# A change to a kernel

A Trainium2 kernel in raw Bass. Each change is traced through the code before it is run; then its result is given, and at the end why.

## The inputs

From the reference program:

~~~python
D_MODEL = 1024
BATCH = 1
SEQ = 256
DEPTH = 2
N_A_LAYERS = DEPTH // 2
N_B_LAYERS = DEPTH - N_A_LAYERS
A_CHUNK = 128
A_GROUPS = 8
A_WIDTH = 2 * D_MODEL
A_GROUP_DIM = A_WIDTH // A_GROUPS
B_HEADS = 16
B_HEAD_DIM = D_MODEL // B_HEADS
B_BLOCK = 256
B_TOPK = 3
B_QCHUNK = 32
N_EXPERTS = 64
TOP_K = 8
N_GROUPS = 8
TOPK_GROUPS = 4
EXPERT_DIM = 256
SHARED_DIM = 256
ROUTED_SCALE = 2.5
MOE_ROW_BLOCK = 128
RMS_EPS = 1e-6
LN_EPS = 1e-5
NEG_INF = -1e30
POOL_GROUPS = 4
POOL_GROUP_DIM = 128
POOL_WIDTH = POOL_GROUPS * POOL_GROUP_DIM
POOL_WINDOWS = (2, 4, 8, 16)
LRU_HEADS = 10
LRU_HEAD_DIM = 128
LRU_WIDTH = LRU_HEADS * LRU_HEAD_DIM
CONV_WIDTH = 4
LRU_C = 8.0
D_FF = 2816
EPS = 1e-6
IN_WIDTH = POOL_WIDTH + 2 * LRU_WIDTH + 2 * D_MODEL
_drawn_inputs = setup_inputs
def setup_inputs(seed=0):
    out = dict(first_inputs(seed))
    for name, value in second_inputs(seed + 1).items():
        if name != "x":
            out[name + "_2"] = value
    return out
def setup_inputs(seed=0):
    import zlib
    import numpy as np
    out = dict(_drawn_inputs(seed))
    spreads = {}
    factors = {'norm_mix': 8.0,
     'norm_ffn': 2.809,
     'a_b_in': 8.0,
     'a_ln_g': 8.0,
     'a_ln_b': 8.0,
     'a_b_s': 8.0,
     'kv_norm': 8.0,
     'kv_ada_b': 8.0,
     'norm_ffn1_2': 4.689,
     'norm_mix_2': 3.841,
     'pool_b_2': 54.765,
     'conv_b_2': 3.251,
     'lru_b_a_2': 48.228,
     'lru_b_x_2': 24.067,
     'norm_ffn2_2': 5.632,
     'final_norm_2': 8.777}
    for name, (base, spread) in spreads.items():
        noise = np.random.default_rng([zlib.crc32(name.encode()), seed]).standard_normal(out[name].shape)
        drawn = base * np.exp(spread * noise) if base else spread * noise
        out[name] = __import__('jax').numpy.asarray(drawn.astype(out[name].dtype))
    for name, factor in factors.items():
        out[name] = (out[name] * factor).astype(out[name].dtype)
    return out
~~~

## The kernel

This version passes the check below. Parts that the changes do not touch are left out, as marked.

~~~python
import concourse.bass as bass
from concourse import mybir
from contextlib import ExitStack
F32 = mybir.dt.float32
F32R = mybir.dt.float32r
BF16 = mybir.dt.bfloat16
I32 = mybir.dt.int32
ALU = mybir.AluOpType
ACT = mybir.ActivationFunctionType
T = 256
D = 1024
KT = 8
# ... lines 13 to 15 left out
NEXP = 16
# ... lines 17 to 23 left out
class Line:
    def __init__(self, sem):
        self.sem, self.n, self.ops, self.seen, self.outer, self.regs = sem, 0, [], {}, [], {}
    def wait(self, *marks):
        for sem, value in marks:
            if self.seen.get(sem.name, 0) < value:
                self.seen[sem.name] = value
                self.ops.append(lambda e, sem=sem, value=value: e.wait_ge(sem, value))
    def do(self, make, *marks):
        self.wait(*marks)
        self.n += 1
        sem = self.sem
        self.ops.append(lambda e: make(e).then_inc(sem, 1))
        return (sem, self.n)
    def quiet(self, make, *marks):
        self.wait(*marks)
        self.ops.append(make)
# ... lines 41 to 45 left out
    def close_if(self):
        body, (self.ops, self.seen, n0, key, more_than) = self.ops, self.outer.pop()
        rise, sem = self.n - n0, self.sem
        def op(e):
# ... lines 50 to 52 left out
            with e.Else():
                e.drain()
                e.sem_inc(sem, rise)
# ... lines 56 to 59 left out
class Slot:
    def __init__(self, ap):
        self.ap, self.free = ap, ()
class Ring:
    def __init__(self, slots):
        self.slots, self.i = slots, 0
    def take(self):
        s = self.slots[self.i % len(self.slots)]
        self.i += 1
        return s
    def part(self, n):
        r = Ring([self.slots[(self.i + j) % len(self.slots)] for j in range(n)])
        self.i += n
        return r
class Unit:
    pass
class Piece:
    pass
def build(
    nc, x, c, ada_w, ada_b, norm_mix, norm_ffn, a_w_in, a_b_in, a_ln_g, a_ln_b, a_w_s, a_b_s,
    a_w_out, kv_norm, kv_ada_w, kv_ada_b, kv_w_k, kv_w_v, b_w_q, b_w_o, moe_router, moe_bias,
    moe_w_gate, moe_w_up, moe_w_down, sh_w_gate, sh_w_up, sh_w_down, final_norm, norm_ffn1_2,
    ffn1_w_up_2, ffn1_w_down_2, norm_mix_2, w_in_2, pool_w_2, pool_b_2, pool_scale_2,
    w_pool_up_2, conv_w_2, conv_b_2, lru_w_a_2, lru_b_a_2, lru_w_x_2, lru_b_x_2, lru_lambda_2,
    w_lru_up_2, w_out_2, norm_ffn2_2, ffn2_w_up_2, ffn2_w_down_2, final_norm_2, out,
):
    ctx = ExitStack()
    with ctx:
        def sb(name, shape, dt=F32):
            return ctx.enter_context(nc.sbuf_tensor(name, shape, dt))
        def sem(name):
            return ctx.enter_context(nc.semaphore(name))
        X = sb("X", [128, KT, T])
        TT = sb("TT", [128, 11, T])
        RS = sb("RS", [128, 2, T])
        rstd, spare = sb("rstd", [128, 4]), sb("spare", [128, 1])
        ident = sb("ident", [128, 128])
        negid = sb("negid", [128, 128], BF16)
        meanm = sb("meanm", [128, 128])
        ones = sb("ones", [128, 128])
        tri = sb("tri", [128, 128])
        stri = sb("stri", [128, 128])
        amask = sb("amask", [128, 256])
        slot0 = {4: sb("slot0", [128, 8]), 2: sb("slot0p", [128, 4])}
        sel4 = sb("sel4", [128, 4])
        eps6, eps5 = sb("eps6", [128, 1]), sb("eps5", [128, 1])
        rc16 = sb("rc16", [128, 4, 16])
        VC = sb("VC", [128, 4, 128])
        AC = sb("AC", [128, 112])
        GS = sb("GS", [128, 40])
        crep = sb("crep", [128, KT, 35])
        arow = sb("arow", [128, 2, T])
        rbias = sb("rbias", [128, 2, 64])
        sm = sb("sm", [128, 932])
        cnt, turn = sb("cnt", [1, 24], I32), sb("turn", [1, 64], I32)
        krow, kcol, ecol = sb("krow", [64, 64]), sb("kcol", [64, 1]), sb("ecol", [64, 1])
        dense = ExitStack()
        def sd(name, shape, dt=F32):
            return dense.enter_context(nc.sbuf_tensor(name, shape, dt))
        sd("raw", [128, NRAW * SLOT])
        PH = sd("PH", [128, 10240])
        whi, wlo = sd("whi", [128, NSPLIT, PIECE], F32R), sd("wlo", [128, NSPLIT, PIECE], F32R)
        hhi, hlo = sd("hhi", [128, KT, T], F32R), sd("hlo", [128, KT, T], F32R)
        HH, HL = sd("HH", [128, 22, T], F32R), sd("HL", [128, 22, T], F32R)
        dense.close()
        dense = ExitStack()
        sd("below", [128, 32768])
        HHf, HLf = sd("HHf", [128, 22, T]), sd("HLf", [128, 22, T])
        dense.close()
        dense = ExitStack()
        sd("below_y", [128, 37888])
        Yf = sd("Yf", [128, KT, T])
        dense.close()
        W = sb("W", [128, NEXP, SLOT])
        XT = sb("XT", [128, 3, 2, D], BF16)
        XG = sb("XG", [128, 2, KT, 128])
        Yhi, Ylo = sb("Yhi", [128, D], F32R), sb("Ylo", [128, D], F32R)
        SO = sb("SO", [128, 2, 2, 128], BF16)
        ST = sb("ST", [128, T], F32R)
        hT = sb("hT", [128, 2, 128])
        PW = sb("PW", [128, 2, T])
        posm, sel, posS = sb("posm", [128, 2, 64]), sb("sel", [128, 2, 64]), sb("posS", [128, 2, 64])
        perm, key, keyc = sb("perm", [64, 64]), sb("key", [64, 64]), sb("keyc", [64, 4])
        prT = sb("prT", [64, 2, T])
        shi, slo = sb("shi", [128, 2, T], F32R), sb("slo", [128, 2, T], F32R)
        wcol = sb("wcol", [128, 2])
        iota = sb("iota", [128, T])
        PS = [ctx.enter_context(nc.psum_tensor(f"ps{i}", [128, 512], F32)) for i in range(8)]
# ... lines 148 to 154 stand in the diff
            lin_banks = Ring(bank[0:4])
            tt = Ring([Slot(TT[:, i, :]) for i in range(11)])
            units, order = [], []
            pieces, nsplit, ntaken = [], [0], [0]
            raw_count, last_in, guards = [0] * (NEXP + NSIDE), [None] * (NEXP + NSIDE), [[] for _ in range(NEXP + NSIDE)]
            slots = [W[:, i, :] for i in range(NEXP)] + [
                t[:, k:k + 8, :].rearrange("p k t -> p (k t)") for k in (8, 0) for t in (HHf, HLf)]
            next_slot, next_two, hold, most_split = [0], [0], [0], [1 << 30]
            outs, lows_due, outs_rest = [], [], []
            split_free, holder, next_lane = [()] * NSPLIT, [None] * NSPLIT, [0]
            def mm(o, l, r, start, stop, *w, mark=False, skip=False):
                def make(e):
                    return e.matmul(o, l, r, start=start, stop=stop, skip_group_check=skip)
                return pe.do(make, *w) if mark else pe.quiet(make, *w)
            def mm3(o, wh, wl, xh, xl, start, stop, *w, mark=False, skip=False):
                mm(o, wh, xh, start, False, *w, skip=skip)
                mm(o, wh, xl, False, False, skip=skip)
                return mm(o, wl, xh, False, stop, mark=mark, skip=skip)
            def transpose(o, i, *w, mark=False, n=128):
                def make(e):
                    return e.transpose(o, i, ident[0:n, 0:n])
                return pe.do(make, *w) if mark else pe.quiet(make, *w)
            def A(o, i, f, *w, **kw):
                return act.do(lambda e: e.activation(o, i, f, **kw), *w)
            def tensor2(line, o, a, b, op, *w):
                return line.do(lambda e: e.tensor_tensor(o, a, b, op), *w)
            def scalar2(line, o, a, s1, op0, s2, op1, *w):
                if op1 is None:
                    return line.do(lambda e: e.tensor_scalar(o, a, s1, None, op0=op0), *w)
                return line.do(lambda e: e.tensor_scalar(o, a, s1, s2, op0=op0, op1=op1), *w)
            def stt(line, o, a, s, b, op0, op1, *w):
                return line.do(lambda e: e.scalar_tensor_tensor(o, a, s, b, op0, op1), *w)
            def copy(line, o, i, *w):
                return line.do(lambda e: e.tensor_copy(o, i), *w)
            def masked_max(o, a, b, top, *w):
                return dve.do(lambda e: e.tensor_tensor_reduce(o, a, b, 1.0, 0.0, ALU.mult, ALU.max, top), *w)
            def recip(o, i, *w):
                return dve.do(lambda e: e.reciprocal(o, i), *w)
            def split(hi, lo, f, fm, *w):
                mh = A(hi, f, ACT.Copy, fm, *w)
                ml = tensor2(dve, lo, f, hi, ALU.subtract, mh, fm, *w)
                return mh, ml
            def emit_split():
                p = holder[pieces[nsplit[0]].lane] = pieces[nsplit[0]]
                nsplit[0] += 1
                unit = p.unit
                ka, kb, ca, cb_ = p.part
                n = (kb - ka) * (cb_ - ca)
                src = unit.raw[:, ka:kb, ca:cb_]
                p.hi = whi[:, p.lane, 0:n].rearrange("p (k c) -> p k c", k=kb - ka)
                p.lo = wlo[:, p.lane, 0:n].rearrange("p (k c) -> p k c", k=kb - ka)
                p.mh = A(p.hi, src, ACT.Copy, unit.here, *split_free[p.lane])
                free = split_free[p.lane]
                def low():
                    p.ml = tensor2(dve, p.lo, src, p.hi, ALU.subtract, p.mh, unit.here, *free)
                    unit.free = (p.mh, p.ml)
                lows_due.append(low)
            def make_unit(spec):
                unit = Unit()
                srcs, parts, view, slot, lane = spec
                if lane is not None:
                    next_lane[0] = lane
                unit.free, unit.index = (), len(units)
                if view:
                    span = ()
                    while len(span) < slot:
                        span += TWOS[next_two[0] % len(TWOS)]
                        next_two[0] += 1
                    unit.slot = span[0]
                elif slot is not None:
                    unit.slot, span = slot, (slot,)
                    if slot < NRAW:
                        next_slot[0] = slot + 1
                else:
                    unit.slot = next_slot[0] % NRAW
                    next_slot[0] += 1
                    span = (unit.slot,)
                unit.before, unit.span = [last_in[i] for i in span], span
                unit.need = max([u.index for u in unit.before if u] + [units[-1].need if units else -1])
                for i in span:
# ... lines 235 to 237 left out
                if view:
                    unit.raw = [slots[i] for i in span]
                    unit.loads = list(zip(view(unit.raw), srcs))
                else:
                    k, c = sum(s.shape[1] for s in srcs), srcs[0].shape[2]
                    unit.raw = slots[unit.slot][:, 0:k * c].rearrange("p (k c) -> p k c", k=k)
# ... lines 244 to 248 left out
                for part in parts:
                    p = Piece()
                    p.unit, p.part, p.done, p.lane = unit, part, False, next_lane[0] % NSPLIT
# ... lines 252 to 262 left out
            def split_ahead(flush=True):
                while (nsplit[0] < min(ntaken[0] + AHEAD, len(pieces), most_split[0])
                       and (holder[pieces[nsplit[0]].lane] is None or holder[pieces[nsplit[0]].lane].done)
# ... lines 266 to 281 left out
            def guard(slots, mark):
                for i in slots:
# ... lines 284 to 286 left out
            def used(p, mark):
                split_free[p.lane], p.done = (mark,), True
# ... lines 289 to 350 left out
            BS = PH[:, 8704:9728].rearrange("p (g t) -> p g t", g=8)
# ... lines 352 to 354 left out
            sp.quiet(lambda e: e.dma_start(cin[0:8, :], c.rearrange("b (n p) -> (b n) p", p=128)).then_inc(s_c, 16))
# ... lines 356 to 379 left out
            vrow(1, "a_b_in", a_b_in); vrow(1, "kv_ada_b", kv_ada_b); vrow(1, "kv_norm", kv_norm)
# ... lines 381 to 394 left out
            for t in range(4):
                at, count, line = 0, 0, act if t == 0 else pool
                for ap, n in vec[t]:
                    line.wait(*([vz[t]] if vz[t] else []))
                    line.quiet(lambda e, t=t, at=at, n=n, ap=ap: e.dma_start(vstage[t][at:at + n, :], ap).then_inc(s_vec[t], 16))
# ... lines 400 to 410 left out
            pool.quiet(lambda e: e.dma_start(rbias[:, :, :].rearrange("p a b -> p (a b)"),
                                             moe_bias.rearrange("a b -> (a b)").partition_broadcast(128)).then_inc(s_rb, 16))
# ... lines 413 to 451 left out
            arows = Ring([Slot(arow[:, i, :]) for i in range(2)])
# ... lines 453 to 465 left out
            def ada_unit(w, vi, q, bias, slot=None, unit=None, load=False):
# ... lines 467 to 469 left out
                if q == 0:
                    if len(row_banks.slots) == 1:
# ... lines 472 to 480 left out
                def finish():
# ... lines 482 to 485 left out
                    ac_done[vi] = tensor2(dve, AC[:, vi * 8:vi * 8 + 8].rearrange("p (q h) -> p h q", h=2),
                                          rb.ap[:, 0:8].rearrange("p (h q) -> p h q", h=2),
                                          col(bias[0], bias[1], 8).rearrange("p (q h) -> p h q", h=2), ALU.add, mk, vc[0])
# ... lines 489 to 506 left out
            def norm_tile(k, mx, by=None):
                s, j = tt.take(), 32 * (k % 4)
                ms = A(s.ap, X[:, k, :], ACT.Square, mx, *s.free)
                def add():
# ... lines 511 to 516 left out
                norm_pending.append(add)
# ... lines 518 to 545 left out
            def modulated(xr, target, marks, ks=range(KT), between=None, ring=tt):
# ... lines 547 to 556 left out
                for k in ks:
# ... lines 558 to 561 left out
                    wait = (m1, *m_gs, *(free if t2 is None else t2.free))
                    if len(ks) > 2 and k in (3, 6):
                        mw = A(w, s.ap, ACT.Identity, *wait, scale=gs[:, k:k + 1], bias=sh[:, k:k + 1])
                    else:
                        mw = scalar2(dve, w, s.ap, gs[:, k:k + 1], ALU.mult, sh[:, k:k + 1], ALU.add, *wait)
# ... lines 567 to 571 left out
            def gs_of(i, scale, g, *w):
                return stt(dve, GS[:, i * 8:i * 8 + 8], scale, 1.0, g, ALU.add, ALU.mult, *w)
# ... lines 574 to 592 left out
            def moe(l, mx, gs, sh, m_gs, hh_free, h_free, first, early, gap, final):
# ... lines 594 to 619 left out
                done = []
                xt_marks = [None] * 4
                def token_rows(q, ready):
                    t, half, bk = q // 2, q % 2, row_bank[q]
                    for kk in range(4):
# ... lines 625 to 627 left out
                        pe.wait(*ready(half * 4 + kk), *bk.free)
                        xt_marks[q] = pe.do(make) if kk == 3 else pe.quiet(make)
                h_marks = [None] * KT
                ready = lambda k: h_marks[k]
                def products(k):
                    for p, o, bk in ((ru, rb.ap[0:64, 0:T], rb), (g0, sg_bank.ap[:, 0:T], sg_bank)):
                        done.append(mm3(o, p.hi[:, k, :], p.lo[:, k, :], xh(k), xl(k), k == 0, k == KT - 1,
# ... lines 635 to 641 left out
                m_router, m_g0 = done[-2:]
# ... lines 643 to 687 left out
                mch = tensor2(dve, ch, sc, rbias[:, l, :].unsqueeze(1).to_broadcast([128, 2, 64]), ALU.add, msc, (s_rb, 16))
# ... lines 689 to 691 left out
                m = tensor2(dve, gsc, tops[:, :, :, 0], tops[:, :, :, 1], ALU.add, m)
# ... lines 693 to 699 left out
                m = scalar2(dve, gm, gn, 1e30, ALU.mult, -1e30, ALU.add, m)
                m = tensor2(dve, grouped(cm), grouped(cm), wide(gm), ALU.add, m, mc)
# ... lines 702 to 707 left out
                m = dve.do(lambda e: e.tensor_reduce(ws, wr, mybir.AxisListType.X, ALU.add), m)
# ... lines 709 to 732 left out
                m1 = stt(dve, posm[:, :, :], pb.ap[:, 0:128].rearrange("p (t e) -> p t e", t=2), 1.0, sel[:, :, :], ALU.add, ALU.mult, m, *hh_free)
                mk = stt(dve, key[:, :], pb.ap[0:64, 128:192], 64.0, krow[:, :], ALU.mult, ALU.add, m_krow)
                mk1 = stt(dve, keyc[:, 0:1], pb.ap[0:64, 192:193], 64.0, kcol[:, :], ALU.mult, ALU.add, m_kcol)
# ... lines 736 to 749 left out
                mk = dve.do(lambda e: e.tensor_reduce(keyc[:, 1:2], key[:, :], mybir.AxisListType.X, ALU.add), mk)
# ... lines 751 to 923 left out
                for line in (pe, act, dve):
                    line.wait(m_cnt)
# ... lines 926 to 962 left out
                for n in range(KT):
                    m = stt(dve, X[:, n, :], bank[n // 2].ap[:, (n % 2) * T:(n % 2 + 1) * T], g2[:, n:n + 1], X[:, n, :],
                            ALU.mult, ALU.add, ms[n | 1], ac_done[l * 6 + 5])
# ... lines 966 to 973 left out
            wT = PH[:, o:o + 1024].rearrange("p (g t) -> p g t", g=8)
            RW = PH[:, o + 1024:o + 2048].rearrange("p (g t) -> p g t", g=8)
            V = PH[:, 0:4096].rearrange("p (t n) -> p t n", t=2)
            UR = Ring([Slot(PH[:, 4096 + i * T:4096 + (i + 1) * T]) for i in range(10)])
# ... lines 978 to 991 left out
                me = copy(dve, X[:, k, :], b.ap[:, 0:T], m)
                b.free = (me,)
                mx.append(me)
            xu.free = (m, m1)
            preload(ACT.Sqrt)
            m = A(rstd[:, 0:2], rstd[:, 2:4], ACT.Sqrt, m1, m_e6, scale=1.0 / D, bias=eps6[:, 0:1])
            m_root = recip(rstd[:, 2:4], rstd[:, 0:2], m)
            columns_of(0)
            marks, xr = [None] * KT, [None] * KT
            ready = lambda k: marks[k]
            v_banks, v_marks, v_pieces = [[lin_banks.take() for _ in range(2)] for _ in range(2)], [[None] * 2 for _ in range(2)], [None] * 2
            def v_tiles(u, ks):
                for k in ks:
                    if k % 4 == 0:
                        v_pieces[u] = piece(v_units[u], k // 4)
                    for t in range(2):
                        v_marks[u][t] = row_tile(v_pieces[u], v_banks[u], hhi, hlo, ready, t, k)
                    if k % 4 == 3:
                        used(v_pieces[u], v_marks[u][1])
            def both(ap):
                return ap.rearrange("p (v k) -> p v k", v=2)
            for q, (u_shift, u_scale) in enumerate(pairs):
                ks = (2 * q, 2 * q + 1)
                if q == 2:
                    v_tiles(0, (2, 3))
                rb = row_banks.take()
                ada_rows(u_shift, rb, 0, True, False)
                if q == 0:
                    R, mR = norm_rows(m_root)
                if q == 2:
                    v_tiles(1, (0, 1))
                if q == 3:
                    v_tiles(0, (4, 5))
                    v_tiles(1, (4, 5))
                m = ada_rows(u_scale, rb, 1, False, True)
                for k in ks:
                    s = tt.take()
                    xr[k] = (s, tensor2(dve, s.ap, X[:, k, :], R, ALU.mult, mR, mx[k], *s.free))
                row = arows.take()
                me = A(row.ap, rb.ap[:, 0:256], ACT.Copy, m, *row.free)
                for h in range(2):
                    m = mm(rb.ap[:, 2 * h:2 * h + 2], row.ap[:, h * 128:(h + 1) * 128], sel4[:, 0:2], True, True, me, m_sel, mark=h == 1, skip=True)
                row.free = (m,)
                m = tensor2(dve, both(AC[:, 0:16])[:, :, 2 * q:2 * q + 2], rb.ap[:, 0:4].rearrange("p (h v) -> p v h", v=2),
                            both(col("ada_b", 0, 16))[:, :, 2 * q:2 * q + 2], ALU.add, m, vc[0])
                rb.free = (m,)
                mg = stt(dve, GS[:, 2 * q:2 * q + 2], AC[:, 8 + 2 * q:10 + 2 * q], 1.0, col("norm_mix", 2 * q, 2), ALU.add, ALU.mult, m, vc[0])
                modulated(xr, (GS[:, 0:8], AC[:, 0:8], (m, mg), hhi, hlo, None, ()), marks, ks=ks)
                if q in (1, 2):
                    v_tiles(q - 1, (2 * q - 2, 2 * q - 1))
                if q < 2:
                    most_split[0] = 2 + 2 * q
                    split_ahead()
                    preload(ACT.Gelu_apprx_tanh)
                if q == 2:
                    m_slot, m_krow, m_kcol, m_neg, m_am, m_rc = late_constants()
                if q == 3:
                    most_split[0] = 1 << 30
                    split_ahead()
            v_tiles(0, (6, 7))
            v_tiles(1, (6, 7))
            fill = ada_steps(0, (2, 4, 3, 5)) + kv_steps + ada_steps(1, (1, 0, 2, 4, 3, 5))
            xh, xl = (lambda k: hhi[:, k, :]), (lambda k: hlo[:, k, :])
            def spatial_weights(step):
                if step == 0:
                    wu = take((a_w_s[0].rearrange("g t s -> t g s"),), slot=side.take())
                    for half in range(2):
                        b = lin_banks.take()
                        for g in range(4):
                            m = transpose(b.ap[:, g * 128:(g + 1) * 128], wu.raw[:, half * 4 + g, :], wu.here, m_id, *b.free, mark=g == 3)
                        mw[0] = tensor2(dve, wT[:, half * 4:half * 4 + 4, :], b.ap[:, :].rearrange("p (g t) -> p g t", g=4),
                                        tri[:, :].unsqueeze(1).to_broadcast([128, 4, 128]), ALU.mult, m, m_tri)
                        b.free = (mw[0],)
                    used_raw(wu, m)
                else:
                    for half in range(2):
                        b = lin_banks.take()
                        m = mm(b.ap[:, :], ones[:, :], wT[:, half * 4:half * 4 + 4, :].rearrange("p g t -> p (g t)"), True, True,
                               mw[0], m_ones, *b.free, mark=True)
                        mw[1] = A(RW[:, half * 4:half * 4 + 4, :], b.ap[:, :].rearrange("p (g t) -> p g t", g=4), ACT.Copy, m)
# ... lines 1072 to 1095 stand in the diff
                    mstat.append((t, i, vs, m2))
                    if len(mstat) > 2:
                        t_, i_, vs_, m_ = mstat.pop(0)
                        dve.do(lambda e, t_=t_, i_=i_, vs_=vs_: e.bn_stats(stats[:, t_, i_, :], vs_), m_)
                if i == 1:
                    for t in range(1, 4):
                        columns_of(t)
                if i in (2, 4):
                    spatial_weights(i - 2)
                if 0 < i < 7:
                    v_units.append(rows_unit(a_w_in[0], 2304 + i * 256))
                for _ in range((0, 2, 1, 1, 1, 1, 1, 1)[i]):
                    fill.pop(0)(side.take())
            for t_, i_, vs_, m_ in mstat:
                m = dve.do(lambda e, t_=t_, i_=i_, vs_=vs_: e.bn_stats(stats[:, t_, i_, :], vs_), m_)
            mv = sm[:, 96:100].rearrange("p (t s) -> p t s", t=2)
            sd = sm[:, 100:102]
            for t in range(2):
                m2 = dve.do(lambda e, t=t: e.bn_aggr(mv[:, t, :], stats[:, t, :, :].rearrange("p i s -> p (i s)")), m)
            ma = A(sd, mv[:, :, 1], ACT.Sqrt, m2, m_e5, bias=eps5[:, 0:1])
            m = recip(sd, sd, ma)
            m_v = [None] * 4
            def v_normal(q, m_sd=m):
                for t in range(2):
                    v = V[:, t, q * 512:(q + 1) * 512]
                    m_v[q] = scalar2(dve, v, v, mv[:, t, 0:1], ALU.subtract, sd[:, t:t + 1], ALU.mult, m_sd)
            hid = [None] * 16
            later = []
            def spatial():
                dt, us, mu = later.pop(0)
                g = dt // 2
                b = lin_banks.take()
                for cth in range(2):
                    m = mm(b.ap[:, cth * 128:(cth + 1) * 128], V[:, cth, dt * 128:(dt + 1) * 128], wT[:, g, :], True, True,
                           m_v[dt // 4], mw[0], *b.free, mark=cth == 1, skip=True)
                def out():
                    s, q = tt.take(), tt.take()
                    mq = stt(dve, q.ap[:, 0:128], RW[:, g, :], col("a_ln_b", dt), BS[:, g, :], ALU.mult, ALU.add, mw[1], (s_bs, 16), vc[0], *q.free)
                    m1 = stt(dve, s.ap.rearrange("p (c t) -> p c t", c=2), b.ap[:, 0:T].rearrange("p (c t) -> p c t", c=2),
                             col("a_ln_g", dt), q.ap[:, 0:128].unsqueeze(1).to_broadcast([128, 2, 128]), ALU.mult, ALU.add, m, mq, *s.free)
                    b.free, q.free = (m1,), (m1,)
                    m2 = tensor2(dve, us.ap, us.ap, s.ap, ALU.mult, m1, mu)
                    s.free = (m2,)
                    mh = A(HH[:, dt, :], us.ap, ACT.Copy, m2)
                    def low():
                        ml = tensor2(dve, HL[:, dt, :], us.ap, HH[:, dt, :], ALU.subtract, mh, m2)
                        us.free = (ml,)
                        hid[dt] = (mh, ml)
                    (outs if dt > 13 else outs_rest).append(low)
                outs.append(out)
            lin_banks = Ring([*bank[0:4], bank[5]])
            for i in range(8):
                def u_out(j, b, m, i=i):
                    us = UR.take()
                    mu = A(us.ap, b.ap[:, 0:T], ACT.Gelu_apprx_tanh, m, vc[0], *us.free, bias=col("a_b_in", 2 * i + j))
                    b.free = (mu,)
                    later.append((2 * i + j, us, mu))
                m_h = linear(a_w_in[0], i * 256, 256, xh, xl, ready, out=u_out)[-1][1]
                if i < 4:
                    outs_rest.append(lambda i=i: v_normal(i))
                for _ in range((0, 0, 2, 2, 2, 2, 3, 3)[i]):
                    spatial()
                fill.pop(0)(NEXP + i % 2 if i < 5 else None)
            def residual_linear(w, gate, mg, kt_ready, xin, xlo_, mx, between, ahead, late=0, mid=None, tick=None):
                new = [None] * KT
                for n in range(0, KT, 2):
                    def out(j, b, m, n=n):
                        k = n + j
                        new[k] = stt(dve, X[:, k, :], b.ap[:, 0:T], gate[:, k:k + 1], X[:, k, :], ALU.mult, ALU.add, m, mx[k], *mg)
                        b.free = (new[k],)
                        norm_tile(k, new[k])
                    m = linear(w, n * 128, 256, xin, xlo_, kt_ready, ahead=ahead, late=0 if n else late, mid=mid, tick=None if n else tick, out=out)[-1][1]
                    if n == KT - 2:
                        outs_flush()
                    between(n)
                    norm_flush(4)
                outs_flush()
                return new, m
            def ends(n, left, ahead):
                if n == 4:
# ... lines 1176 to 1243 left out
            KF = PH[:, 0:2048].rearrange("p (k t) -> p k t", k=KT)
            QF = PH[:, 2048:4096].rearrange("p (k t) -> p k t", k=KT)
            VT = PH[:, 4096:6144].rearrange("p (t n) -> p t n", t=2)
            m_k, m_q, m_vt = [None] * KT, [None] * KT, [None] * 4
            spc, spc2 = sm[:, 892:912], sm[:, 912:932]
            def softplus():
# ... lines 1250 to 1254 left out
                m1 = scalar2(dve, c_, b_, 2.0, ALU.add, None, None, m)
# ... lines 1256 to 1258 left out
                m = scalar2(dve, d_, c_, 1.0 / 19, ALU.mult, 1.0 / 17, ALU.add, m1)
                for n in (15, 13, 11, 9, 7, 5, 3, 1):
                    m = tensor2(dve, d_, d_, c_, ALU.mult, m)
                    m = scalar2(dve, d_, d_, 1.0 / n, ALU.add, None, None, m)
                m = tensor2(dve, d_, d_, b_, ALU.mult, m)
                m1 = scalar2(dve, a, lam, -1.0, ALU.mult, 0.0, ALU.max, m)
                m = stt(dve, a, d_, 2.0, a, ALU.mult, ALU.add, m1)
# ... lines 1266 to 1268 left out
            Sb = [Slot(PH[:, 6144 + i * 384:6144 + (i + 1) * 384]) for i in range(NP)]
            PT = [Slot(PH[:, 6144 + (NP + i) * 384:6144 + (NP + i + 1) * 384]) for i in range(NP)]
# ... lines 1271 to 1273 left out
            def scores(h):
                bs = [score_banks.take() for _ in range(2)]
                for q0, c0, n in ((0, 0, 128), (128, 128, 256)):
                    for j, b in enumerate(bs):
# ... lines 1278 to 1281 left out
            def exps(h):
                (b, m), S = hs[h], Sb[h % NP]
                m0 = dve.do(lambda e: e.tensor_tensor_reduce(S.ap[:, 0:128], b.ap[:, 0:128], amask[:, 128:256], 1.0, -3e38, ALU.add,
                                                             ALU.max, mxs[:, h, 0:1]), m, m_am, *S.free)
                m1 = dve.do(lambda e: e.tensor_tensor_reduce(S.ap[:, 128:384], b.ap[:, 128:384], amask[:, :], 1.0, -3e38, ALU.add,
# ... lines 1287 to 1435 left out
            def after(n, new):
                scaled((n, n + 1), new, lambda k: GS[:, k:k + 1], (m_gg,), False)
                if n == 6:
                    pe.wait(m_by)
# ... lines 1440 to 1444 left out
            def twice_sums():
                norm_flush()
                return PH, A(PH[:, 0:2 * T], st.ap, ACT.Copy, norm_last[0])
# ... lines 1448 to 1471 left out
            def residual2(w, factor, kt_ready, xin, xlo_, mx, gnext, free, late=0):
                new = [None] * KT
                preload(ACT.Sqrt)
                for n in range(0, KT, 2):
                    def out(j, b, m, n=n):
                        k = n + j
                        if factor is None:
                            new[k] = tensor2(dve, X[:, k, :], b.ap[:, 0:T], X[:, k, :], ALU.add, m, mx[k], *ready_tab[k])
                        else:
                            new[k] = stt(dve, X[:, k, :], b.ap[:, 0:T], factor, X[:, k, :], ALU.mult, ALU.add, m, mx[k], *ready_tab[k])
# ... lines 1482 to 1541 left out
            AB = [PH[:, i * T:(i + 1) * T] for i in range(10)]
            IV = [PH[:, 2560 + i * T:2560 + (i + 1) * T] for i in range(10)]
            HB = PH[:, 5120:7680]
            o = 7680
            UB = Ring([Slot(PH[:, o + i * 259:o + (i + 1) * 259]) for i in range(3)]
                      + [Slot(arow[:, :, :].rearrange("p a t -> p (a t)")[:, 0:259])])
            o += 3 * 259
            PB = [PH[:, o + i * 272:o + (i + 1) * 272] for i in range(6)]
            m_pad = None
            for s in UB.slots:
# ... lines 1552 to 1557 left out
            def mixer(l, mx, m_hid, gnext):
# ... lines 1559 to 1566 left out
                def lru(step, i, res):
# ... lines 1568 to 1574 left out
                    def conv():
# ... lines 1576 to 1580 left out
                        for k in (2, 1, 0):
                            for j, (u, mu) in enumerate(us, 2 * i):
                                v = vs[j % 2]
                                v[1] = stt(dve, v[0].ap, u.ap[:, k:k + T], cw(k, j), v[0].ap, ALU.mult, ALU.add, v[1])
# ... lines 1585 to 1611 left out
                def inputs(j0, j1):
                    for j in range(j0, j1):
                        stage[j] = stt(dve, IV[j], AB[j], 1.0, IV[j], ALU.add, ALU.mult, *stage[j])
                def pool_in(step, i, res):
                    for j, (b, m) in enumerate(res):
# ... lines 1617 to 1620 left out
                        for s in range(g + 1):
                            nxt = PB[4 + s % 2]
                            mc = tensor2(pool, nxt[:, 16:272], cur[:, 16:272], cur[:, 16 - (1 << s):272 - (1 << s)], ALU.add, mc, *pm[-1:])
# ... lines 1624 to 1639 left out
                def pool_out():
                    hs = []
                    for g, b in enumerate(pbk):
                        s = tt.take()
                        m1 = scalar2(dve, s.ap, b.ap[:, g % 2 * T:(g % 2 + 1) * T], col("pool_b", l * 4 + g), ALU.add,
# ... lines 1645 to 1663 left out
                def scan(step, i, res):
# ... lines 1665 to 1670 left out
                    def recur():
                        for j in (2 * i, 2 * i + 1):
                            hs.append(tensor2(dve, IV[j], IV[j], HB[:, j * T:(j + 1) * T], ALU.mult, msq[0], stage[j]))
                        for j in (2 * i, 2 * i + 1):
                            t1 = tt.take()
                            hs.append((t1, dve.do(lambda e, t1=t1, j=j: e.tensor_tensor_scan(t1.ap, AB[j], IV[j], 0.0, ALU.mult, ALU.add),
# ... lines 1677 to 1689 left out
                def up_out(step, i, res):
                    for j, (b, m) in enumerate(res):
                        g = gate(2 * i, j)
                        g_marks[2 * i, j] = stt(dve, g, g, 1.0, b.ap[:, 0:T], ALU.add, ALU.mult, m, g_marks[2 * i, j])
# ... lines 1694 to 1728 left out
                def sums(i):
                    ss = []
                    for j, (b, m) in enumerate(lru_up[i]):
                        s = tt.take()
                        m1 = stt(dve, s.ap, gate(2 * i + 1, j), 1.0, b.ap[:, 0:T], ALU.add, ALU.mult, m, g_marks[2 * i + 1, j], *s.free)
                        b.free = (m1,)
                        ss.append((s, m1))
                    for j, (s, m1) in enumerate(ss):
                        m2 = tensor2(dve, s.ap, s.ap, gate(2 * i, j), ALU.add, m1, g_marks[2 * i, j])
# ... lines 1738 to 1752 left out
            OUT = PH[:, 0:2048].rearrange("p (t n) -> p t n", t=2)
# ... lines 1754 to 1780 left out
            for unit in units:
                per = -(-len(unit.loads) // len(unit.span))
                for n, (dst, src) in enumerate(unit.loads):
                    if n % per == 0:
                        i, old = unit.span[n // per], unit.before[n // per]
                        sp.wait(*(old.free if old else ()))
                        for at, mark in guards[i]:
                            if (old.index if old else -1) < at <= unit.index:
                                sp.wait(mark)
                    if isinstance(src, tuple):
                        src, reg, place, mark = src
                        if reg not in sp.regs:
                            sp.regs[reg] = None
                            sp.wait(mark)
                            sp.load(reg, place, 63)
                        sp.quiet(lambda e, dst=dst, src=src, reg=reg, i=unit.slot:
                                 e.dma_start(dst, src(sp.regs[reg])).then_inc(s_raw[i], 16))
                    else:
                        sp.quiet(lambda e, dst=dst, src=src, i=unit.slot: e.dma_start(dst, src).then_inc(s_raw[i], 16))
            for q in range(4):
                t, h = q % 2, q // 2 * 512
                sp.wait(mo[q])
                sp.quiet(lambda e, t=t, h=h: e.dma_start(out[0, t * 128:(t + 1) * 128, h:h + 512], OUT[:, t, h:h + 512]).then_inc(s_out, 16))
            sp.wait((s_out, 64))
# ... lines 1805 to 1823 left out
_INS = ['x', 'c', 'ada_w', 'ada_b', 'norm_mix', 'norm_ffn', 'a_w_in', 'a_b_in', 'a_ln_g', 'a_ln_b', 'a_w_s', 'a_b_s',
# ... lines 1825 to 1848 left out
~~~

## The check

Each version is built for the chip and then run in the instruction-level simulator with its race detector on. The run must end, and the outputs must be finite and agree with the reference within bounds. A version can fail by a data race, a semaphore race, a deadlock, NaN or inf, wrong values, a read of memory that it has not written, or a refusal by the build. The simulator fills memory that was never written with NaN and refuses most reads of bytes that still belong to an earlier tile.

## Change 1, to the kernel above

~~~diff
--- before.py
+++ after.py
@@ -148,7 +148,7 @@
         s_pe, s_act, s_dve, s_pool = sem("s_pe"), sem("s_act"), sem("s_dve"), sem("s_pool")
         s_raw = [sem(f"s_raw{i}") for i in range(NEXP + NSIDE)]
         s_vec, s_c, s_rb, s_out = [sem(f"s_vec{i}") for i in range(4)], sem("s_c"), sem("s_rb"), sem("s_out")
-        s_bb, s_bs = [sem("s_bb0"), sem("s_bb1")], sem("s_bs")
+        s_bb, s_bs = sem("s_bb"), sem("s_bs")
         def program(plan):
             pe, act, dve, pool, sp = Line(s_pe), Line(s_act), Line(s_dve), Line(s_pool), Line(None)
             bank = [Slot(p[:, :]) for p in PS]
@@ -1072,24 +1072,21 @@
                         b.free = (mw[1],)
             mw = [None, None]
             stats = sm[:, 0:96].rearrange("p (t i s) -> p t i s", t=2, i=8)
-            bb_free = [(), ()]
-            bbt = [Slot(PH[:, 9728 + i * T:9728 + (i + 1) * T]) for i in range(2)]
-            mstat = []
+            mstat, v_done = [], []
+            pool.quiet(lambda e: e.dma_start(PH[:, 4096:6144], a_b_in[0, 2048:4096].partition_broadcast(128)).then_inc(s_bb, 16))
             for i in range(8):
-                bs = bbt[i % 2]
-                pool.wait(*bs.free)
-                pool.quiet(lambda e, i=i, bs=bs: e.dma_start(bs.ap, a_b_in[0, 2048 + i * 256:2048 + (i + 1) * 256].partition_broadcast(128))
-                           .then_inc(s_bb[i % 2], 16))
                 if i == 3:
+                    pool.wait(v_done[1])
                     pool.quiet(lambda e: e.dma_start(BS.rearrange("p g t -> p (g t)"),
                                                      a_b_s[0].rearrange("g t -> (g t)").partition_broadcast(128)).then_inc(s_bs, 16))
                 done = (list(zip(v_banks[i], v_marks[i])) if i < 2 else
                         linear_rows(v_units[i], hhi, hlo, ready))
+                v_done.append(done[1][1])
                 for t, (b, m) in enumerate(done):
                     s = tt.take()
-                    m1 = tensor2(dve, s.ap, b.ap[:, 0:256], bs.ap, ALU.add, m, (s_bb[i % 2], 16 * (i // 2 + 1)), *s.free)
+                    m1 = tensor2(dve, s.ap, b.ap[:, 0:256], UR.slots[i].ap, ALU.add, m, (s_bb, 16), *s.free)
                     b.free = (m1,)
-                    bs.free = (m1,)
+                    UR.slots[i].free = (m1,)
                     vs = V[:, t, i * 256:(i + 1) * 256]
                     m2 = A(vs, s.ap, ACT.Gelu_apprx_tanh, m1)
                     s.free = (m2,)
~~~

### Trace

**Step 1. Hunks in order.**
- Semaphores: `s_bb` goes from a list of two to one semaphore, named `s_bb`.
- Setup before the V loop: `bb_free` and `bbt` (PH columns 9728 to 10240) go. `v_done` arrives, and one pool DMA puts `a_b_in[0, 2048:4096]`, broadcast, into `PH[:, 4096:6144]`, incrementing `s_bb` by 16.
- Loop head: `bs = bbt[i % 2]`, `pool.wait(*bs.free)` and the per-trip DMA go. At i == 3, `pool.wait(v_done[1])` precedes the BS DMA.
- After `done`: `v_done.append(done[1][1])`.
- Bias add: operand `bs.ap` becomes `UR.slots[i].ap`, the wait becomes `(s_bb, 16)`, and the released slot becomes `UR.slots[i]`.

**Step 2. The semaphore.** Is any old indexed use left? The printed lines use `s_bb` only in the declaration, the DMA and the bias add, and all three change together. One DMA adds 16 and the only wait value is 16. The Trainium skill's DMA page says only the full 16 means that all data has landed, and that two DMAs in flight on one semaphore can meet each other's waits. Only one DMA uses this one, so no other increment can meet the wait. `dve.wait` records it in `seen`, so the first add carries it and later adds on the same in-order line are behind it.

**Step 3. Which bytes the adds read.** `UR = Ring([Slot(PH[:, 4096 + i * T:4096 + (i + 1) * T]) for i in range(10)])` with T = 256.
- i = 0: slot columns 4096 to 4352, holding bias entries 2048 to 2304.
- i = 1: 4352 to 4608, entries 2304 to 2560.
- i = 4: 5120 to 5376, entries 3072 to 3328.
- i = 7: 5888 to 6144, entries 3840 to 4096.

The old DMA fetched `2048 + i * 256` to `2048 + (i + 1) * 256`, the same entries. Source and destination are both 2048 wide, over 128 partitions. `UR` is built directly after `V`, before this loop, so the name exists. The add reads one PSUM operand (`b.ap`) and one SBUF operand, as before. Each operand is 256 columns.

**Step 4. Neighbours in PH during the loop.** Does the wide destination cover something live? `V = PH[:, 0:4096]` ends where the bias begins. The V writes at i = 7, t = 1 are `V[:, 1, 1792:2048]`, PH columns 3840 to 4096, so they stop at the edge. `BS` is 8704 to 9728. `wT` and `RW` start at `o` and take 2048 columns; the definition of `o` is left out. The UR ring itself ends at 6656, and 6656 + 2048 = 8704 is just where BS starts, so an `o` of 6656 fits the layout. For `wT` to touch the bias, `o` would have to be below 6144, which would also overlap live UR slots later in `u_out`, while `spatial` still reads `wT`. That closes it without the hidden line.

**Step 5. UR's own use, after the loop.** Could `u_out` overwrite a bias row not yet read? The loop sets `UR.slots[i].free = (m1,)` twice per trip. After t = 1 it holds the later DVE mark, which on an in-order counted line implies the t = 0 read too. `UR.i` is still 0, since the loop indexes `slots` and never calls `take`. In `u_out`, `us = UR.take()` gives slots 0 to 7 for the first eight tiles, and `A(us.ap, ..., *us.free, ...)` waits on that `m1`. Slots 8 and 9 have `free = ()` and held no bias. On wrapping, `low` replaces `us.free` by `(ml,)`. The ACT write also follows the DMA write, because `m1` itself waited on `s_bb`.

**Step 6. Removed waits on pool.** Gone is `pool.wait(*bs.free)`: nothing on trips 0 and 1, then m1 of trips 0 to 5. Its own purpose, protecting the two-slot reuse, has vanished, because each bias row has a separate slot written once.

A side effect was that the BS DMA at i = 3 came after m1 of trip 1, which waits on `v_marks[1][1]`. The new `pool.wait(v_done[1])` restores that PE order. At i == 3 the list has three entries, so index 1 exists. For i < 2, `done` is `list(zip(v_banks[i], v_marks[i]))`, so `done[1][1]` is the mark of tile t = 1. For larger i the `enumerate(done)` unpacking `(b, m)` shows the same shape.

What is lost is the one DVE step after that PE mark. It read `bbt` and PSUM and wrote a `tt` slot, none of them BS. The BS readers, in `spatial`, keep `(s_bs, 16)`.

**Step 7. Can the new wait block?** `v_marks[1][1]` gets its final value from `v_tiles(1, (6, 7))`, emitted before the loop. Those PE instructions cannot depend on pool work emitted after the wait. Pool work that they might need, such as constants, precedes it on the pool line. The bias DMA is issued ahead of the wait, so DVE is not held by it. No cycle.

**Step 8. Earlier owners of PH 4096 to 6144.** The DMA has no explicit wait. Is there an earlier access nothing orders? Among the printed lines before it, PH is only named for views, and no printed instruction accesses these columns. `cin` and `vstage` have their definitions left out. Another alias is `W`, whose `W[:, i, :]` slots start at the bottom of the same dense area as `raw` and so extend over PH. A unit with a slot between NRAW and NEXP could have been loaded there early. The visible explicit slots near here are `side.take()` and `NEXP + i % 2`. The latter lies in HHf/HLf; `side` is left out. Units with `slot=None` use `next_slot[0] % NRAW`, in `raw` below PH. The old first DMA into 9728 had no wait either, but that proves nothing about other columns. No printed line gives an early occupant, so this remains the open risk, not a finding.

**Step 9. Later occupants.** `KF`, `QF` and `VT` reuse PH in a later phase. They follow the same UR tiles that already lay in these columns, and the bias reads precede those through `us.free`. The new reads add no late access.

**Step 10. Weighing.** Data, counts, shapes and reuse all hold. The riskiest new access is the unwaited broadcast into `PH[:, 4096:6144]`: its later overwrite is closed by `UR.slots[i].free = (m1,)` with `*us.free` in `u_out`, and its earlier side shows no conflicting printed access. A pass is expected; if it fails, a data race with a hidden early user of these columns is the likeliest.

Verdict before the run: it passes the check (chance of passing: 80 in 100).

### Result

The version passed the check.

## Why change 1 passed

A near version failed with a semaphore race:

~~~text
SemaphoreRace: Pool (I-47788) increments semaphore 131:s_bb0 from 16 to 32 and is not ordered after DVE (I-35463)'s wait for it >= 16, which can be met by Pool (I-47785) (incremented it to 16) and also by this update: on hardware the wait may pass after either.
~~~

From that version to this one:

~~~diff
--- before.py
+++ after.py
@@ -149,5 +149,5 @@
         s_raw = [sem(f"s_raw{i}") for i in range(NEXP + NSIDE)]
         s_vec, s_c, s_rb, s_out = [sem(f"s_vec{i}") for i in range(4)], sem("s_c"), sem("s_rb"), sem("s_out")
-        s_bb, s_bs = [sem("s_bb0"), sem("s_bb1")], sem("s_bs")
+        s_bb, s_bs = sem("s_bb"), sem("s_bs")
         def program(plan):
             pe, act, dve, pool, sp = Line(s_pe), Line(s_act), Line(s_dve), Line(s_pool), Line(None)
@@ -1074,20 +1074,18 @@
             stats = sm[:, 0:96].rearrange("p (t i s) -> p t i s", t=2, i=8)
             mstat, v_done = [], []
+            pool.quiet(lambda e: e.dma_start(PH[:, 4096:6144], a_b_in[0, 2048:4096].partition_broadcast(128)).then_inc(s_bb, 16))
             for i in range(8):
-                bs = UR.slots[i]
-                pool.wait(*(v_done[max(i - 4, 0)] if i > 1 else ()))
-                pool.quiet(lambda e, i=i, bs=bs: e.dma_start(bs.ap, a_b_in[0, 2048 + i * 256:2048 + (i + 1) * 256].partition_broadcast(128))
-                           .then_inc(s_bb[i % 2], 16))
                 if i == 3:
+                    pool.wait(v_done[1])
                     pool.quiet(lambda e: e.dma_start(BS.rearrange("p g t -> p (g t)"),
                                                      a_b_s[0].rearrange("g t -> (g t)").partition_broadcast(128)).then_inc(s_bs, 16))
                 done = (list(zip(v_banks[i], v_marks[i])) if i < 2 else
                         linear_rows(v_units[i], hhi, hlo, ready))
-                v_done.append((done[1][1],))
+                v_done.append(done[1][1])
                 for t, (b, m) in enumerate(done):
                     s = tt.take()
-                    m1 = tensor2(dve, s.ap, b.ap[:, 0:256], bs.ap, ALU.add, m, (s_bb[i % 2], 16 * (i // 2 + 1)), *s.free)
+                    m1 = tensor2(dve, s.ap, b.ap[:, 0:256], UR.slots[i].ap, ALU.add, m, (s_bb, 16), *s.free)
                     b.free = (m1,)
-                    bs.free = (m1,)
+                    UR.slots[i].free = (m1,)
                     vs = V[:, t, i * 256:(i + 1) * 256]
                     m2 = A(vs, s.ap, ACT.Gelu_apprx_tanh, m1)
~~~

The place most likely to break was the bias add's wait on the broadcast. It holds because one DMA fills all eight rows, `PH[:, 4096:6144]`, and is the only increment of `s_bb`; `(s_bb, 16)` is its full count and nothing else can meet it.

The near version loaded one row per trip on `s_bb[i % 2]`. Its third load, at i = 2, waited only on `v_done[0]`, a PE mark. That shows the trip's matmuls finished, not that DVE had passed its wait for 16 or that the first load's increment, which that wait counted, had come. So Pool could take `s_bb0` from 16 to 32 with that wait still open, as the message says.

In the kernel before change 1, `pool.wait(*bs.free)` held that load behind trip 0's `m1`, a DVE mark set after the wait.

The rule comes from the message: an increment that could also meet an earlier wait must be ordered after that wait or after the increments that the wait counted. The Trainium skill's DMA page gives a hardware reason: with two DMAs in flight on one semaphore, a later one's partial completions can fill the count before the earlier has landed. The near version on a chip was not run.

Overwriting is closed by `UR.slots[i].free = (m1,)` and `*us.free` in `u_out`.

The trace in hindsight. Step 2 decided it: one DMA, one increment of 16, one wait value. Step 5 closed the reuse of the rows. Step 6 is false where it says that what is lost is "the one DVE step after that PE mark": the old mark, trip 1's last `m1`, stood behind all DVE work emitted before it, of which `v_marks[1][1]`, emitted before the loop, covers none of the loop's. So at least the four adds of trips 0 and 1 and one `bn_stats` are no longer ahead of the BS DMA; none of these touches BS, so its conclusion stands. Step 6 also gives the removed wait's purpose as "protecting the two-slot reuse" and leaves out that it also ordered the increments of each semaphore after the DVE waits; step 2 covers that for this version. Step 4 reasoned around the hidden `o`, and step 8 rested on left-out lines for `cin`, `vstage` and `side`. The pass settles step 8's doubt in the simulator: no earlier access to these columns raced with the broadcast.

To carry over. When a DMA semaphore is reused across trips and the issuing queue's wait is changed from the consumer's mark to the mark of another engine, check that each increment is still ordered after every earlier wait it could meet, or after the increments that the wait counted; a single DMA with a single wait value needs no such order.
